# A change to a kernel

A Trainium2 kernel in raw Bass. Each change is traced through the code before it is run; then its result is given, and at the end why.

## The inputs

From the reference program:

~~~python
D_MODEL = 1024
BATCH = 1
SEQ = 512
DEPTH = 2
EPS = 1e-6
NEG_INF = -1e30
FORCED_SCORE = 1e9
NSA_HEADS = 8
NSA_KV_GROUPS = 2
NSA_HEAD_DIM = 64
CMP_BLOCK = 32
CMP_STRIDE = 16
CMP_HIDDEN = 256
SEL_BLOCK = 64
SEL_TOP_N = 16
WINDOW = 512
NSA_Q_BLOCK = 64
MLA_HEADS = 8
MLA_Q_RANK = 256
MLA_KV_RANK = 128
MLA_NOPE_DIM = 64
MLA_ROPE_DIM = 32
MLA_V_DIM = 64
ROPE_THETA = 10000.0
ATTN_Q_BLOCK = 128
REL_BUCKETS = 32
REL_MAX_DIST = 128
CONV_WIDTH = 3
D_FF = 2816
N_EXPERTS = 8
TOP_K = 2
D_FF_EXPERT = 1408
MOE_ROW_BLOCK = 256
NSA_Q_W = NSA_HEADS * NSA_HEAD_DIM
NSA_KV_W = NSA_KV_GROUPS * NSA_HEAD_DIM
NSA_GATE_W = NSA_HEADS * 3
EVEN_IN_SIZES = (NSA_Q_W,) + (NSA_KV_W,) * 6 + (NSA_GATE_W, MLA_Q_RANK, MLA_KV_RANK, MLA_ROPE_DIM)
EVEN_IN_W = sum(EVEN_IN_SIZES)
MIX_OUT_W = NSA_HEADS * NSA_HEAD_DIM + MLA_HEADS * MLA_V_DIM
DEPTH_2 = 1
CHUNK = 64
D_MIX = D_MODEL
LRU_WIDTH = D_MIX // 4
LRU_HEADS = 4
LRU_HEAD_DIM = LRU_WIDTH // LRU_HEADS
CONV_WIDTH_2 = 4
def setup_inputs(seed=0):
    out = dict(first_inputs(seed))
    for name, value in second_inputs(seed + 1).items():
        if name != "x":
            out[name + "_2"] = value
    return out
def setup_inputs(seed=0):
    import zlib
    import numpy as np
    out = dict(_drawn_inputs(seed))
    spreads = {}
    factors = {'nsa_q_norm': 6.854,
     'nsa_k_norm': 3.498,
     'mla_cq_norm': 3.376,
     'mla_ckv_norm': 3.224,
     'mla_q_norm': 4.216,
     'mla_k_norm': 4.639,
     'moe_b_router': 2.858,
     'norm1_g_2': 3.114,
     'lru_ba_2': 64.0,
     'lru_bx_2': 22.343,
     'lru_norm_g_2': 15.873,
     'fox_qnorm_g_2': 7.646,
     'fox_knorm_g_2': 7.891,
     'fox_norm_g_2': 14.781,
     'rwkv_w2_2': 8.0,
     'rwkv_a0_2': 5.802,
     'rwkv_kk_2': 145.45,
     'rwkv_ka_2': 6.065,
     'rwkv_ln_g_2': 33.444,
     'rwkv_ln_b_2': 35.089,
     'norm2_g_2': 3.843,
     'router_gb_2': 36.051,
     'router_eb_2': 37.465,
     'conv_b_2': 2.739}
    for name, (base, spread) in spreads.items():
        noise = np.random.default_rng([zlib.crc32(name.encode()), seed]).standard_normal(out[name].shape)
        drawn = base * np.exp(spread * noise) if base else spread * noise
        out[name] = jnp.asarray(drawn.astype(out[name].dtype))
    for name, factor in factors.items():
        out[name] = (out[name] * factor).astype(out[name].dtype)
    return out
~~~

## The kernel

This version passes the check below. Parts that the changes do not touch are left out, as marked.

~~~python
import math
from contextlib import ExitStack, contextmanager
import numpy as np
import concourse.bass as bass
from concourse import mybir
F32 = mybir.dt.float32
F32R = mybir.dt.float32r
ALU = mybir.AluOpType
ACT = mybir.ActivationFunctionType
AX = mybir.AxisListType
P = 128
SEQ, DM = 512, 1024
NT = SEQ // P
KD = DM // P
# ... lines 15 to 17 left out
def stage(nc, name, sems):
    handles = {s: nc.alloc_semaphore(f"{name}_{s}") for s in sems.split()}
    with nc.Block(name=name, no_gpsimd_drain=True) as block:
        yield block, handles
    nc.clear_and_free_semaphores(list(handles.values()))
    nc.all_engine_barrier(sem_only=True)
class Steps:
    def __init__(self, eng, sem):
        self.eng, self.sem, self.n = eng, sem, 0
    def __call__(self, ins):
        self.n += 1
        ins.then_inc(self.sem, 1)
# ... lines 30 to 43 stand in the diff
            @block.sync
            def _(sp):
# ... lines 46 to 53 stand in the diff
            for t in range(NT):
                nc.scalar.activation(xs[:, t], x[:, t], ACT.Copy, scale=ss[:, 3, t:t + 1]).then_inc(s["scaled"], 1)
            if ahead is not None:
# ... lines 57 to 67 stand in the diff
            if clear is not None:
                clear()
            if gain_loaded is not None:
                dve.wait_ge(*gain_loaded)
            for t in range(NT):
                dve.wait_ge(s["turned"], t + 1)
                for h in range(2):
                    g = bcast(gain[:, 4 * h:4 * h + 4].unsqueeze(2), [P, 4, P])
                    nc.vector.tensor_tensor(xnT[:, 4 * h:4 * h + 4, t * P:(t + 1) * P],
# ... lines 77 to 83 stand in the diff
                    ins = nc.tensor.transpose(PS[:, 2 * t + k // 4, (k % 4) * P:(k % 4 + 1) * P],
                                              xs[:, t].rearrange("p (m k) -> p k m", k=KD)[:, k], C.ident[:, :])
                ins.then_inc(s["turned"], 1)
# ... lines 87 to 99 stand in the diff
        @block.gpsimd
        def _(pool):
            constants(Steps(pool, s["made"]))
        def half(t, h):
# ... lines 104 to 112 stand in the diff
                act.wait_ge(s["turned"], t + 1)
                for h in ((0, 1) if t < 2 else (0,)):
                    ins = nc.scalar.activation(*half(t, h), ACT.Copy)
# ... lines 116 to 127 stand in the diff
            dve.wait_ge(s["rstd"], 1)
            dve.wait_ge(*loaded)
            for t in range(NT):
                nc.vector.scalar_tensor_tensor(out=xs[:, t], in0=x[:, t], scalar=ss[:, 3, t:t + 1], in1=gain,
                                               op0=ALU.mult, op1=ALU.mult).then_inc(s["scaled"], 1)
            for t in (2, 3):
                dve.wait_ge(s["turned"], t + 1)
                nc.vector.tensor_copy(*half(t, 1)).then_inc(s["placed_v"], 1)
            for a in range(2):
                dve.wait_ge(s["logit"], 2 * a + 2)
                nc.vector.tensor_copy(lg[:, 2 * a * P:(2 * a + 2) * P], PS[0:n, 6 + a, 0:2 * P]).then_inc(s["kept"], 1)
# ... lines 139 to 142 left out
        def _(pe):
# ... lines 144 to 151 left out
            def logits(t):
                pe.wait_ge(s["placed_a"], t + 1)
                if t >= 2:
                    pe.wait_ge(s["placed_v"], t - 1)
                for k in range(KD):
                    ins = nc.tensor.matmul(PS[0:n, 6 + t // 2, t % 2 * P:(t % 2 + 1) * P], w[:, k], xnT[:, k, t * P:(t + 1) * P], start=k == 0, stop=k == KD - 1)
                ins.then_inc(s["logit"], 1)
# ... lines 159 to 166 stand in the diff
                logits(t - 1)
            logits(NT - 1)
# ... lines 169 to 171 left out
def products(nc, C, name, jobs, ready=None, chained=False, loads=None):
    with stage(nc, name, "made taken steps") as (block, s):
        PS = C.PS
# ... lines 175 to 191 left out
            steps = Steps(dve, s["steps"])
# ... lines 193 to 199 left out
def norm_features(nc, C, name, groups, eps=EPS):
# ... lines 201 to 203 left out
    with ExitStack() as mem, stage(nc, name, "squared summed logged rstd steps normed") as (block, s):
        sq = mem.enter_context(nc.sbuf_tensor(name + "_sq", [P, 4, SEQ], F32))
        rs = mem.enter_context(nc.sbuf_tensor(name + "_rs", [P, 2 * B, SEQ], F32))
        tt = mem.enter_context(nc.sbuf_tensor(name + "_tt", [P, 2, SEQ], F32))
        ec = mem.enter_context(nc.sbuf_tensor(name + "_eps", [P, 1], F32))
        PS = C.PS
# ... lines 210 to 225 left out
                    nc.gpsimd.tensor_tensor(sq[rows, m % 4, 0:n], src, src, ALU.mult).then_inc(s["squared"], 1)
# ... lines 227 to 255 left out
            step = Steps(dve, s["steps"])
# ... lines 257 to 280 left out
def attention(nc, C, name, pairs, loads=None, beside=None):
# ... lines 282 to 289 left out
        PS = C.PS
# ... lines 291 to 387 left out
                nc.vector.tensor_tensor(at, at, bias[:, :, wb - w:wb], ALU.add).then_inc(s["biased"], 1)
# ... lines 389 to 423 left out
def split_product(nc, out, left, right, start, stop):
    (lh, ll), (rh, rl) = left, right
    nc.tensor.matmul(out, lh, rl, start=start, stop=False)
    nc.tensor.matmul(out, ll, rh, start=False, stop=False)
    return nc.tensor.matmul(out, lh, rh, start=False, stop=stop)
def low_alias(nc, name, shape):
    size = 4 * math.prod(shape[1:])
    return nc.alloc_sbuf_tensor_at(name, shape, F32R, offset=nc.sbuf_base - size)
def f32(ap):
    return ap.bitcast(F32)
def load_projection(sp, w, source, come, ks):
    for k in ks:
        sp.dma_start(w[k], source[:, k]).then_inc(come[k], 16)
def load_head_pairs(sp, w, source, come, ks):
    half = SEQ // HD // 2
    for k in ks:
# ... lines 440 to 447 stand in the diff
        outs = [(t, h) for t in range(NT) for h in range(2)]
# ... lines 449 to 473 stand in the diff
                dve.wait_ge(s["y_high"], k + 1)
                nc.vector.tensor_tensor(yL[:, k], yT[:, k], f32(yH[:, k]), ALU.subtract).then_inc(s["y_split"], 1)
                dve.wait_ge(s["w_high"], k + 1)
                nc.vector.tensor_tensor(wL[k], w[k], f32(wH[:, k]), ALU.subtract).then_inc(s["w_split"], 1)
# ... lines 478 to 484 stand in the diff
    with ExitStack() as mem, stage(nc, name, "made taken steps x_high x_split high split") as (block, s):
        if wH is None:
            wH = mem.enter_context(nc.sbuf_tensor(name + "_wH", [P, RH, KD, P], F32R))
        PS = C.PS
# ... lines 489 to 534 left out
            steps = Steps(dve, s["steps"])
# ... lines 536 to 558 left out
def gated_parts(nc, C, name, xnT, x, parts, F, wg, wu, wd):
# ... lines 560 to 567 left out
    with ExitStack() as mem:
        def sb(n, shape, dt=F32R):
            return mem.enter_context(nc.sbuf_tensor(name + n, shape, dt))
# ... lines 571 to 578 left out
        PS = C.PS
# ... lines 580 to 582 left out
        def first_pieces(sp):
            for c in range(UR):
                load_up(sp, 0, c)
        def first_high(act):
            for c in range(2):
# ... lines 588 to 594 stand in the diff
            def load_down(e, d):
# ... lines 596 to 608 left out
        def _(pe):
# ... lines 610 to 612 left out
            for e in range(parts):
# ... lines 614 to 624 left out
                for d in range(ND):
# ... lines 626 to 629 left out
                    for t in range(NT):
                        if c == 0:
                            pe.wait_ge(s["y_taken"], e * 8 + d // NF * NT + t + 1)
                        tok = slice(t * P, (t + 1) * P)
# ... lines 634 to 721 left out
class RouteTiles:
    def __init__(self, nc, mem, name, NC, NE, NW, OVER, V):
        def sb(n, shape, dt=F32):
            return mem.enter_context(nc.sbuf_tensor(name + n, shape, dt))
        self.nc, self.NE, self.CAP, self.OVER, self.NC, self.V = nc, NE, P + OVER, OVER, NC, V
# ... lines 727 to 731 left out
        self.x_come = nc.alloc_semaphore(name + "_x_come")
    def constants(self, mem, name, n):
        def sb(s, shape):
            return mem.enter_context(self.nc.sbuf_tensor(name + s, shape, F32))
        self.before, self.qi, self.slot, self.token = sb("_before", [P, P]), sb("_qi", [P, 16]), sb("_slot", [P, self.CAP]), mem.enter_context(self.nc.sbuf_tensor(name + "_token", [P, NT, 2], F32R))
# ... lines 737 to 755 left out
def plan_passes(nc, C, name, tiles, hits, token_rows, kept, pick, weigh, exps, busy, weights=None, token_weights=None, ring=None):
    Q, NC, NE, CAP, OVER, V = 16, len(hits), tiles.NE, tiles.CAP, tiles.OVER, tiles.V
    table, dests = tiles.table, tiles.dests
    def sb(n, shape, m):
        return m.enter_context(nc.sbuf_tensor(name + n, shape, F32))
# ... lines 761 to 769 left out
        PS = C.PS
# ... lines 771 to 816 left out
            step = Steps(dve, s["steps"])
# ... lines 818 to 918 left out
        self.loaded = [nc.alloc_semaphore(f"{name}_loaded{r}") for r in range(self.R)]
# ... lines 920 to 931 left out
        flat, come = self.w[:, i % self.R, 0:self.size(i)], self.loaded[i % self.R]
# ... lines 933 to 938 left out
        src = (self.wg if kind == "gate" else self.wu)(e, c)[:, n * self.HK:(n + 1) * self.HK]
# ... lines 940 to 948 left out
def sorted_passes(nc, C, name, x, xnT, ring, tiles, Q, NE, F, NW, OVER, V, least, weights, store_tile=None):
    table, dests, ids, x_come = tiles.table, tiles.dests, tiles.ids, tiles.x_come
    NF, HK, chunks, items = ring.NF, ring.HK, ring.chunks, ring.items
    R, AHEAD, CUT, size, w = ring.R, ring.AHEAD, ring.CUT, ring.size, ring.w
# ... lines 953 to 955 left out
    token_rows = C.token_rows[name]
# ... lines 957 to 964 left out
    after = lambda offset, last=NI - 1: {min(4 * c + offset, last): c for c in range(NC)}
# ... lines 966 to 979 left out
        def sb(n, shape, dt=F32R):
            return mem.enter_context(nc.sbuf_tensor(name + n, shape, dt))
        wH, wL = sb("_wH", [P, S, HK * 512]), sb("_wL", [P, S, HK * 512])
# ... lines 983 to 998 left out
        PS, used = C.PS, s["used"]
# ... lines 1000 to 1209 left out
                    nc.tensor.matmul(PS[:, 2 * t + half, :], M[:, t], OH[:, cols], start=False, stop=True).then_inc(s["summed"], 1)
# ... lines 1211 to 1306 left out
            step = Steps(dve, s["steps"])
# ... lines 1308 to 1325 left out
                    nc.vector.tensor_tensor(x[:, t], x[:, t], back[:, i % 4], ALU.add).then_inc(s["added"], 1)
# ... lines 1327 to 1406 left out
    C = Consts()
    C.PS = mem.enter_context(nc.psum_tensor("PS", [P, 8, 512], F32))
    C.ident = mem.enter_context(nc.sbuf_tensor("ident", [P, P], F32))
    C.ones = mem.enter_context(nc.sbuf_tensor("ones", [P, P], F32))
    C.ones64 = mem.enter_context(nc.sbuf_tensor("ones64", [P, P], F32))
    C.causal = mem.enter_context(nc.sbuf_tensor("causal", [P, P], F32))
    C.one = mem.enter_context(nc.sbuf_tensor("one", [P, 1], F32))
    C.root_of_one = mem.enter_context(nc.sbuf_tensor("root_of_one", [P, 1], F32))
    C.gains = mem.enter_context(nc.sbuf_tensor("gains", [P, 3, KD], F32))
    C.gains_come = nc.alloc_semaphore("gains_come")
# ... lines 1417 to 1500 left out
        def sb(name, shape, m=mem):
            return m.enter_context(nc.sbuf_tensor("ev_" + name, shape, F32))
        yT = sb("yT", [P, 8, SEQ])
        yL = low_alias(nc, "ev_yT_low", [P, 8, SEQ])
        front = sb("front", [P, 4, DM])
        frontL = low_alias(nc, "ev_front_low", [P, 4, DM])
# ... lines 1507 to 1509 left out
        come = [nc.alloc_semaphore(f"ev_wout{k}") for k in range(KD)]
# ... lines 1511 to 1517 left out
        ring = low_alias(nc, "ev_ring", [P, 2, KD, P])
        TcT = sb("TcT", [P, 2, SEQ])
        relb, none = sb("relb", [BUCKETS + 1, NH]), mem.enter_context(nc.sbuf_tensor("ev_none", [P, 32], U32))
        gx, gq, gk, gcq, gckv, gm = (sb(n, [P, w]) for n, w in (
            ("gx", KD), ("gq", 1), ("gk", 3), ("gcq", 2), ("gckv", 1), ("gm", 6)))
        loaded = {n: nc.alloc_semaphore("ev_loaded_" + n) for n in "gx small x0 x1 x2 x3 tables scratch bias zero w0 w1 w2 w3 w4 cmp mla rope".split()}
# ... lines 1524 to 1571 left out
                    ss = sb("ss", [P, 4, NT], m0)
# ... lines 1573 to 1622 left out
                        nc.vector.tensor_scalar(ss[:, 1], ss[:, 0], 1.0 / DM, EPS, ALU.mult, ALU.add).then_inc(s["mean"], 1)
# ... lines 1624 to 1642 left out
                            nc.tensor.matmul(PS[0:NH, 5 + i, :], relb[:, :], E[:, i * SEQ:(i + 1) * SEQ], start=True, stop=True)                                 .then_inc(s["made"], 1)
# ... lines 1644 to 1743 left out
        back = sb("wout", [P, 4, DM])
        backL = low_alias(nc, "ev_wout_low", [P, 4, DM])
# ... lines 1746 to 1754 left out
        sq = mem.enter_context(nc.sbuf_tensor("ev_hidden_sq", [P, len(srcs), SEQ], F32))
        rs = mem.enter_context(nc.sbuf_tensor("ev_hidden_rs", [FSUMS, SEQ], F32))
        tt = mem.enter_context(nc.sbuf_tensor("ev_hidden_tt", [FSUMS, SEQ], F32))
        both = mem.enter_context(nc.sbuf_tensor("ev_hidden_both", [P, SEQ], F32R))
        ec = mem.enter_context(nc.sbuf_tensor("ev_hidden_eps", [P, 1], F32))
        PS = C.PS
# ... lines 1761 to 1776 left out
            step = Steps(pool, s["made"])
# ... lines 1778 to 1844 left out
            step = Steps(dve, s["steps"])
# ... lines 1846 to 1871 left out
            nc.vector.tensor_tensor(both[low], rs[low], f32(both[low]), ALU.subtract).then_inc(s["rstd"], 1)
# ... lines 1873 to 1884 left out
        def sb(name, shape):
            return mem.enter_context(nc.sbuf_tensor("ev_cs_" + name, shape, F32))
        st, sc = sb("st", [P, 2, SEQ]), sb("sc", [P, 2, NT, 4, 32])
        sq, rs, tt, ec, m = sb("sq", [P, 64]), sb("rs", [P, 64]), sb("tt", [P, 64]), sb("ec", [P, 1]), sb("m", [P, 3, 32])
        PS = C.PS
# ... lines 1890 to 1904 left out
            nc.tensor.matmul(PS[:, 5, 0:64], C.ones64[:, :], sq[:, :], start=True, stop=True).then_inc(s["summed"], 1)
# ... lines 1906 to 1945 left out
            step = Steps(dve, s["steps"])
# ... lines 1947 to 1987 left out
        def sb(name, shape):
            return mem.enter_context(nc.sbuf_tensor("lh_" + name, shape, F32))
# ... lines 1990 to 2181 left out
def mixer_odd(nc, C, D, x, xnT):
    TAPS = 3
    with ExitStack() as mem:
        def sb(name, shape, m=mem):
            return m.enter_context(nc.sbuf_tensor("od_" + name, shape, F32))
# ... lines 2187 to 2189 left out
        front = sb("front", [P, 4, DM])
        frontL = low_alias(nc, "od_front_low", [P, 4, DM])
        come = [nc.alloc_semaphore(f"od_wout{k}") for k in range(KD)]
        wout = D["od_w_out"][0].rearrange("(k p) n -> p k n", p=P)
# ... lines 2194 to 2234 left out
        split_features(nc, C, "od_in", xnT, C.xL, xH, jobs, chained=True, loads=load_rest)
        memW.close()
# ... lines 2237 to 2243 stand in the diff
    step(nc.vector.tensor_reduce(top, scores, AX.X, ALU.max))
# ... lines 2245 to 2248 left out
def moe_top2(nc, C, D, x, xnT):
    NE, F = D["moe_w_gate"].shape[1], D["moe_w_gate"].shape[3]
    gv, uv = (D[n][0].rearrange("e (p k) f -> e p k f", k=KD) for n in ("moe_w_gate", "moe_w_up"))
    dv = D["moe_w_down"][0].rearrange("e (c p) d -> e p c d", p=P)
    cut = lambda v: lambda e, c: v[e][:, :, c * 512:min((c + 1) * 512, F)]
# ... lines 2254 to 2271 stand in the diff
                top_pair(nc, step, score[:, :, :], tiles, pair, one, two, rest, shape)
            def weigh(dve, step, s):
                nc.vector.tensor_tensor(pair[:, 3], pair[:, 2], pair[:, 0], ALU.subtract).then_inc(s["paired"], 1)
                dve.wait_ge(s["exped"], 1)
                step(nc.vector.tensor_scalar(pair[:, 1], pair[:, 4], 1.0, None, ALU.add))
                step(nc.vector.reciprocal(pair[:, 0], pair[:, 1]))
                step(nc.vector.tensor_tensor(pair[:, 2], pair[:, 4], pair[:, 0], ALU.mult))
# ... lines 2279 to 2289 stand in the diff
    F = D["ffn_w_gate"].shape[2] // parts
# ... lines 2291 to 2293 left out
def moe_groups(nc, C, D, x, xnT, store_tile):
    NE, F = D["exp_w_gate_2"].shape[1], D["exp_w_gate_2"].shape[3]
    NG = D["router_gw_2"].shape[2]
    PG = NE // NG
    gv, uv = (D[n][0].rearrange("(g h e) (p k) f -> g h p k e f", g=NG, h=2, k=KD) for n in ("exp_w_gate_2", "exp_w_up_2"))
    dv = D["exp_w_down_2"][0].rearrange("(g e) (c p) d -> g p (e c) d", g=NG, p=P)
# ... lines 2300 to 2316 stand in the diff
            chosen, w = sb("chosen", [P, NT, NG, PG], front), sb("w", [P, NT, PG], front)
            one, two, rest = (sb(n, [P, NT, PG], front) for n in ("one", "two", "rest"))
            pair = sb("pair", [P, 5, NT], front)
# ... lines 2320 to 2342 left out
            def exps(act, s):
                act.wait_ge(s["paired"], 1)
# ... lines 2345 to 2354 stand in the diff
CHUNK = 64
# ... lines 2356 to 2363 left out
def second_inputs(nc, C, D, xnT, xH, win, W, WL, wfl, loaded, pieces, small, smalls, cols, taps, wa, wx, xa, ga, fq, fq_even, fk, fk_even, fv, fl, pm, yT, decay):
    xL, PS = C.xL, C.PS
    RH, NF, NV = 3, 4, NT + 1
# ... lines 2367 to 2376 left out
    with ExitStack() as mem, stage(nc, "s_in", sems) as (block, s):
        def sb(n, shape, dt=F32):
            return mem.enter_context(nc.sbuf_tensor("s_in_" + n, shape, dt))
        wH = sb("wH", [P, RH, KD, P], F32R)
        xc, r, i_, la, h = (sb(n, [P, 2, SEQ]) for n in ("xc", "r", "i", "la", "h"))
        lc, lf, ones_row = sb("lc", [P, 6, 2]), sb("lf", [8, SEQ]), sb("one_row", [8, SEQ])
        sq, rs, tt, ec = sb("sq", [P, 4, SEQ]), sb("rs", [P, 4, SEQ]), xa[:, :, 0:SEQ], sb("eps", [P, 1])
# ... lines 2384 to 2388 left out
        def weights(j):
# ... lines 2390 to 2535 left out
        def _(dve):
# ... lines 2537 to 2653 left out
                if j == 17:
                    newton((8,), LW)
# ... lines 2656 to 2668 stand in the diff
            cols[n] = sb(n, [P, w])
        taps = sb("taps", [P, 4, 2])
# ... lines 2671 to 2679 left out
        come = [nc.alloc_semaphore(f"s_wout{k}") for k in range(KD)]
        wout = D["w_out_2"][0].rearrange("(k p) n -> p k n", p=P)
        wouts, woutsL = [fox[:, k] for k in range(KD)], [foxL[:, k] for k in range(KD)]
# ... lines 2683 to 2698 left out
        with ExitStack() as memW:
# ... lines 2700 to 2702 left out
            def clear():
# ... lines 2704 to 2707 left out
            def first_pieces(sp):
# ... lines 2709 to 2717 left out
        At, Bt, Kt, Rt, al, gl, bonus, rs, eLx, enL, eL = (
            memF.enter_context(nc.sbuf_tensor("rw_" + n, [P, 2, SEQ], F32)) for n in
            ("At", "Bt", "Kt", "Rt", "al", "gl", "bonus", "rs", "eLx", "enL", "eL"))
        masks, ocol, ec = sb("rw_masks", [P, 6, P], memF), sb("rw_ocol", [P, 2], memF), sb("rw_eps", [P, 1], memF)
        with ExitStack() as m:
# ... lines 2723 to 2727 left out
            for m in range(4):
                pairs.append(dict(q=[fq_even[:, m], fq[:, m]], k=[fk_even[:, m], fk[:, m]],
                                  v=lambda kb, n, m=m: fv[:, kb, (2 * m + n) * HD:(2 * m + n + 1) * HD], bias=causal, gate=None, first=None,
                                  start=True, stop=True, rows=[slice(n * HD, (n + 1) * HD) for n in range(2)], out=yT[:, 2 + m]))
# ... lines 2732 to 2738 stand in the diff
class ThirdBranch:
    sems = "shifted mixed kk first_low gates opened summed_low glc rooted cum past grown unit scaled_b affine keyed bonused bonus_sum bonus_done steps_d steps_a steps_p squared normsum nlog nroot"
    def __init__(self, nc, C, pm, cols, low, yT, At, Bt, Kt, Rt, al, gl, bonus, rs, eLx, enL, eL, restart, ocol, ec, shift, loaded):
# ... lines 2742 to 2896 left out
def rwkv(nc, C, D, yT, xnT, pm, cols, prep, spare, At, Bt, Kt, Rt, al, gl, bonus, eLx, enL, eL, masks):
    PR, HH = 2, 4
    with ExitStack() as mem:
        def sb(name, shape, m=mem):
            return m.enter_context(nc.sbuf_tensor("rw_" + name, shape, F32))
        p = pm[:, :, 1:]
        with ExitStack() as m:
# ... lines 2904 to 3029 left out
            with stage(nc, "rw_chunks", "made taken_v taken_a opened steps_v states_made states rows_made rows outs_made outs") as (block, s):
# ... lines 3031 to 3098 left out
                def _(dve):
# ... lines 3100 to 3109 left out
                    for c in range(7):
                        dve.wait_ge(s["states_made"], c + 1)
                        end = (c + 1) * CHUNK - 1
                        for hp in range(2):
                            nc.vector.tensor_tensor(S[half(hp), c + 1], PS[half(hp), slot[c % 2] + hp, 0:P].rearrange("p (b d) -> p b d", b=2),
                                                    bcast(eL[half(hp), :, end:end + 1], [HD, PR, HD]), ALU.mult).then_inc(s["states"], 1)
                        if c % 2 or c == 6:
                            t = c // 2
# ... lines 3118 to 3129 stand in the diff
        ec = sb("eps", [P, 2])
        PS = C.PS
# ... lines 3132 to 3137 stand in the diff
        @block.tensor
        def _(pe):
            def product(n, k):
                t, h = outs[n]
                tok, cols_ = slice(t * P, (t + 1) * P), slice(h * 512, (h + 1) * 512)
                return split_product(nc, PS[:, n, :], (yH[:, k, tok], yL[:, k, tok]), (wH[:, k, cols_], wL[k][:, cols_]), k == 0, k == KD - 1)
# ... lines 3144 to 3166 left out
        def _(act):
# ... lines 3168 to 3180 left out
            for i in range(2):
                act.wait_ge(s["summed"], i + 1)
                nc.scalar.activation(rs[:, i], PS[:, 6 + i, :], ACT.Ln, bias=ec[:, 0:1], scale=1.0 / HD).then_inc(s["logged"], 1)
            for i in range(2):
                act.wait_ge(s["logged"], i + 2)
# ... lines 3186 to 3191 stand in the diff
            def low(k):
                dve.wait_ge(s["y_high"], k + 1)
                nc.vector.tensor_tensor(yL[:, k], yT[:, k], f32(yH[:, k]), ALU.subtract).then_inc(s["y_split"], 1)
                dve.wait_ge(s["w_high"], k + 1)
# ... lines 3196 to 3225 left out
            for i in range(2):
                dve.wait_ge(s["biased"], i + 1)
                nc.vector.tensor_tensor(yT[:, 6 + i], centred[:, i], gl[:, i], ALU.mult).then_inc(s["gated"], 1)
            for k in (5, 6, 7):
                low(k)
# ... lines 3231 to 3237 stand in the diff
             "ones_row": lambda: np.ones((1, NH), np.float32), "wkv_masks": wkv_masks, "chunk_restart": chunk_restart}
def two_blocks(nc, D, out):
    stored = nc.alloc_semaphore("out_stored")
    with ExitStack() as mem:
        x = mem.enter_context(nc.sbuf_tensor("x", [P, NT, DM], F32))
        xnT = mem.enter_context(nc.sbuf_tensor("xnT", [P, KD, SEQ], F32))
# ... lines 3244 to 3249 stand in the diff
        C.slots = {n: dram(n + "_slots", [a, 1], U32) for n, a in most.items()}
        C.made_rows = {n: dram(n + "_made", [a, DM]) for n, a in most.items()}
        C.token_rows = {n: dram(n + "_tokens", [SEQ, DM]) for n in most}
# ... lines 3253 to 3263 stand in the diff
                sp.wait_ge(stored, 16 * NT)
# ... lines 3265 to 3277 left out
~~~

## The check

Each version is built for the chip and then run in the instruction-level simulator with its race detector on. The run must end, and the outputs must be finite and agree with the reference within bounds. A version can fail by a data race, a semaphore race, a deadlock, NaN or inf, wrong values, a read of memory that it has not written, or a refusal by the build. The simulator fills memory that was never written with NaN and refuses most reads of bytes that still belong to an earlier tile.

## Change 1, to the kernel above

~~~diff
--- before.py
+++ after.py
@@ -30,14 +30,14 @@
         self.eng.wait_ge(self.sem, self.n)
 def bcast(ap, shape):
     return ap.to_broadcast(shape)
-def keep_awake(nc, C):
-    for _ in range(24):
+def keep_awake(nc, C, n=24):
+    for _ in range(n):
         nc.tensor.transpose(C.PS[:, 7, 0:P], C.ident[:, :], C.ident[:, :])
 def stay_busy(nc, C, n, bank=7):
     for _ in range(n):
         nc.tensor.matmul(C.PS[:, bank, 0:P], C.ident[:, :], C.ones[:, :], start=True, stop=True)
-def norm_transpose(nc, C, x, gain, xnT, xs, name, loads=None, gain_loaded=None, clear=None, ahead=None):
-    with ExitStack() as mem, stage(nc, name, "squared_a squared_v mean root rstd scaled turned placed") as (block, s):
+def norm_transpose(nc, C, x, gain, xnT, xs, name, loads=None, gain_loaded=None, clear=None, ahead=None, squared=False):
+    with ExitStack() as mem, stage(nc, name, "squared_a squared_v summed mean root rstd scaled turned placed") as (block, s):
         ss = mem.enter_context(nc.sbuf_tensor(name + "_ss", [P, 4, NT], F32))
         PS = C.PS
         if loads is not None:
@@ -46,8 +46,9 @@
                 loads(sp)
         @block.scalar
         def _(act):
-            for t in (0, 1):
-                nc.scalar.activation(xs[:, t], x[:, t], ACT.Square, accum_out=ss[:, 0, t:t + 1]).then_inc(s["squared_a"], 1)
+            if not squared:
+                for t in (0, 1):
+                    nc.scalar.activation(xs[:, t], x[:, t], ACT.Square, accum_out=ss[:, 0, t:t + 1]).then_inc(s["squared_a"], 1)
             act.wait_ge(s["mean"], 1)
             nc.scalar.activation(ss[:, 2], ss[:, 1], ACT.Sqrt).then_inc(s["root"], 1)
             act.wait_ge(s["rstd"], 1)
@@ -57,11 +58,15 @@
                 ahead(act)
         @block.vector
         def _(dve):
-            for t in (2, 3):
-                nc.vector.tensor_tensor_reduce(out=xs[:, t], in0=x[:, t], in1=x[:, t], scale=1.0, scalar=0.0, op0=ALU.mult,
-                                               op1=ALU.add, accum_out=ss[:, 0, t:t + 1]).then_inc(s["squared_v"], 1)
-            dve.wait_ge(s["squared_a"], 2)
-            dve.wait_ge(s["squared_v"], 2)
+            if squared:
+                nc.vector.tensor_tensor(ss[:, 0], C.square_sums[:, 0], C.square_sums[:, 1], ALU.add).then_inc(s["summed"], 1)
+                dve.wait_ge(s["summed"], 1)
+            else:
+                for t in (2, 3):
+                    nc.vector.tensor_tensor_reduce(out=xs[:, t], in0=x[:, t], in1=x[:, t], scale=1.0, scalar=0.0, op0=ALU.mult,
+                                                   op1=ALU.add, accum_out=ss[:, 0, t:t + 1]).then_inc(s["squared_v"], 1)
+                dve.wait_ge(s["squared_a"], 2)
+                dve.wait_ge(s["squared_v"], 2)
             nc.vector.tensor_scalar(ss[:, 1], ss[:, 0], 1.0 / DM, EPS, ALU.mult, ALU.add).then_inc(s["mean"], 1)
             dve.wait_ge(s["root"], 1)
             nc.vector.reciprocal(ss[:, 3], ss[:, 2]).then_inc(s["rstd"], 1)
@@ -77,7 +82,7 @@
                                             PS[:, 2 * t + h].rearrange("p (k c) -> p k c", k=4), g, ALU.mult).then_inc(s["placed"], 1)
         @block.tensor
         def _(pe):
-            keep_awake(nc, C)
+            keep_awake(nc, C, 10 if squared else 24)
             for t in range(NT):
                 pe.wait_ge(s["scaled"], t + 1)
                 for k in range(KD):
@@ -87,13 +92,14 @@
             pe.wait_ge(s["placed"], 1)
             stay_busy(nc, C, 12, 0)
 def norm_route(nc, C, name, x, xs, xnT, gain, w, bias, score, n, loads, loaded, rows_kept, kept, constants):
-    with ExitStack() as mem, stage(nc, name, "squared_a squared_v mean root rstd scaled turned placed_a placed_v logit kept by_token made") as (block, s):
+    with ExitStack() as mem, stage(nc, name, "summed mean root rstd scaled turned placed_a placed_v logit kept by_token made") as (block, s):
         ss = mem.enter_context(nc.sbuf_tensor(name + "_ss", [P, 4, NT], F32))
         lg = mem.enter_context(nc.sbuf_tensor(name + "_lg", [n, SEQ], F32))
         PS = C.PS
         @block.sync
         def _(sp):
-            loads(sp)
+            if loads is not None:
+                loads(sp)
             for t in range(NT):
                 sp.wait_ge(s["scaled"], t + 1)
                 sp.dma_start(rows_kept[t * P:(t + 1) * P], xs[:, t]).then_inc(kept, 16)
@@ -104,9 +110,6 @@
             return xnT[:, 4 * h:4 * h + 4, t * P:(t + 1) * P], PS[:, 2 * (t % 3) + h].rearrange("p (k c) -> p k c", k=4)
         @block.scalar
         def _(act):
-            for t in (0, 1):
-                nc.scalar.activation(xnT[:, 2 * t:2 * t + 2].rearrange("p a b -> p (a b)"), x[:, t], ACT.Square,
-                                     accum_out=ss[:, 0, t:t + 1]).then_inc(s["squared_a"], 1)
             act.wait_ge(s["mean"], 1)
             nc.scalar.activation(ss[:, 2], ss[:, 1], ACT.Sqrt).then_inc(s["root"], 1)
             for t in range(NT):
@@ -116,12 +119,8 @@
                 ins.then_inc(s["placed_a"], 1)
         @block.vector
         def _(dve):
-            for t in (2, 3):
-                nc.vector.tensor_tensor_reduce(out=xnT[:, 2 * t:2 * t + 2].rearrange("p a b -> p (a b)"), in0=x[:, t], in1=x[:, t],
-                                               scale=1.0, scalar=0.0, op0=ALU.mult, op1=ALU.add,
-                                               accum_out=ss[:, 0, t:t + 1]).then_inc(s["squared_v"], 1)
-            dve.wait_ge(s["squared_a"], 2)
-            dve.wait_ge(s["squared_v"], 2)
+            nc.vector.tensor_tensor(ss[:, 0], C.square_sums[:, 0], C.square_sums[:, 1], ALU.add).then_inc(s["summed"], 1)
+            dve.wait_ge(s["summed"], 1)
             nc.vector.tensor_scalar(ss[:, 1], ss[:, 0], 1.0 / DM, EPS, ALU.mult, ALU.add).then_inc(s["mean"], 1)
             dve.wait_ge(s["root"], 1)
             nc.vector.reciprocal(ss[:, 3], ss[:, 2]).then_inc(s["rstd"], 1)
@@ -159,8 +158,7 @@
             def by_token(t):
                 pe.wait_ge(s["kept"], t // 2 + 1)
                 return nc.tensor.transpose(PS[:, 2, t * n:(t + 1) * n], lg[:, t * P:(t + 1) * P], C.ident[0:n, 0:n])
-            keep_awake(nc, C)
-            stay_busy(nc, C, 16)
+            keep_awake(nc, C, 10)
             turn(0)
             for t in range(1, NT):
                 turn(t)
@@ -440,8 +438,27 @@
         for n in range(2):
             head = k + n * half
             sp.dma_start(w[k][n * HD:(n + 1) * HD], source[head * HD:(head + 1) * HD]).then_inc(come[k], 16)
-def add_projection(nc, C, name, yT, yL, w, wL, x, source, come, early, paired=()):
-    with ExitStack() as mem, stage(nc, name, "y_high w_high y_split w_split made") as (block, s):
+def router_tensors(nc, C, mem, name, logits):
+    C.route_gain = mem.enter_context(nc.sbuf_tensor(name + "_gain", [P, DM], F32))
+    C.route_w = mem.enter_context(nc.sbuf_tensor(name + "_w_router", [P, KD, logits], F32))
+    C.route_b = mem.enter_context(nc.sbuf_tensor(name + "_b_router", [P, logits], F32))
+    return DM + (KD + 1) * logits
+def router_tensors_at(nc, C, base, name, logits):
+    C.route_gain = nc.alloc_sbuf_tensor_at(name + "_gain", [P, DM], F32, offset=base)
+    C.route_w = nc.alloc_sbuf_tensor_at(name + "_w_router", [P, KD, logits], F32, offset=base + 4 * DM)
+    C.route_b = nc.alloc_sbuf_tensor_at(name + "_b_router", [P, logits], F32, offset=base + 4 * (DM + KD * logits))
+    return DM + (KD + 1) * logits
+def load_router(sp, C, gain, weights, come):
+    sp.dma_start(C.route_gain[:, :], gain.partition_broadcast(P).rearrange("p a n -> p (a n)")).then_inc(come, 16)
+    a = 0
+    for w, b in weights:
+        n = w.shape[2]
+        sp.dma_start(C.route_w[:, :, a:a + n], w[0].rearrange("(p k) n -> p k n", k=KD)).then_inc(come, 16)
+        sp.dma_start(C.route_b[:, a:a + n], b.partition_broadcast(P).rearrange("p a n -> p (a n)")).then_inc(come, 16)
+        a += n
+def add_projection(nc, C, name, yT, yL, w, wL, x, source, come, early, paired=(), ahead=None):
+    EARLY, LATE = range(KD - 2), range(KD - 2, KD)
+    with ExitStack() as mem, stage(nc, name, "y_high w_high y_split w_split made added") as (block, s):
         yH = mem.enter_context(nc.sbuf_tensor(name + "_yH", [P, KD, SEQ], F32R))
         wH = mem.enter_context(nc.sbuf_tensor(name + "_wH", [P, KD, DM], F32R))
         PS = C.PS
@@ -449,25 +466,38 @@
         @block.sync
         def _(sp):
             load_projection(sp, w, source, come, range(early, KD))
+            if ahead is not None:
+                ahead(sp)
         @block.scalar
         def _(act):
             for k in range(KD):
                 nc.scalar.activation(yH[:, k], yT[:, k], ACT.Copy).then_inc(s["y_high"], 1)
                 act.wait_ge(come[k], 32 if k in paired else 16)
                 nc.scalar.activation(wH[:, k], w[k], ACT.Copy).then_inc(s["w_high"], 1)
+            for n, (t, h) in enumerate(outs):
+                act.wait_ge(s["added"], n + 1)
+                nc.scalar.activation(PS[:, n, :], x[:, t, h * 512:(h + 1) * 512], ACT.Square, accum_out=C.square_sums[:, h, t:t + 1])
             nc.scalar.activation(C.root_of_one[:, :], C.one[:, :], ACT.Sqrt)
         @block.tensor
         def _(pe):
             stay_busy(nc, C, 12)
-            for k in range(KD):
+            def product(n, k):
+                t, h = outs[n]
+                tok, cols = slice(t * P, (t + 1) * P), slice(h * 512, (h + 1) * 512)
+                return split_product(nc, PS[:, n, :], (yH[:, k, tok], yL[:, k, tok]), (wH[:, k, cols], wL[k][:, cols]),
+                                     k == 0, k == KD - 1)
+            for k in EARLY:
                 pe.wait_ge(s["y_split"], k + 1)
                 pe.wait_ge(s["w_split"], k + 1)
-                for n, (t, h) in enumerate(outs):
-                    tok, cols = slice(t * P, (t + 1) * P), slice(h * 512, (h + 1) * 512)
-                    ins = split_product(nc, PS[:, n, :], (yH[:, k, tok], yL[:, k, tok]), (wH[:, k, cols], wL[k][:, cols]),
-                                        k == 0, k == KD - 1)
-                    if k == KD - 1:
-                        ins.then_inc(s["made"], 1)
+                for n in range(len(outs)):
+                    product(n, k)
+            for k in LATE:
+                pe.wait_ge(s["y_split"], k + 1)
+                pe.wait_ge(s["w_split"], k + 1)
+            for n in range(len(outs)):
+                for k in LATE:
+                    ins = product(n, k)
+                ins.then_inc(s["made"], 1)
         @block.vector
         def _(dve):
             for k in range(KD):
@@ -478,7 +508,7 @@
             for n, (t, h) in enumerate(outs):
                 dve.wait_ge(s["made"], n + 1)
                 dst = x[:, t, h * 512:(h + 1) * 512]
-                nc.vector.tensor_tensor(dst, PS[:, n, :], dst, ALU.add)
+                nc.vector.tensor_tensor(dst, PS[:, n, :], dst, ALU.add).then_inc(s["added"], 1)
 def split_features(nc, C, name, xnT, xL, xH, jobs, plain=(), chained=False, loads=None, wH=None):
     RH = 2
     NP = len(plain)
@@ -588,7 +618,7 @@
                 act.wait_ge(ups[c], 32)
                 nc.scalar.activation(upH[:, c], up[:, c], ACT.Copy)
         norm_transpose(nc, C, x, C.gains[:, 0], xnT, hT[:, 0:8].rearrange("p (t a) b -> p t (a b)", a=2), name + "_norm",
-                       first_pieces, (C.gains_come, 48), ahead=first_high)
+                       first_pieces, (C.gains_come, 48), ahead=first_high, squared=True)
         block, s = mem.enter_context(stage(nc, name, sems))
         @block.sync
         def _(sp):
@@ -2237,7 +2267,8 @@
         back = sb("wout", [P, 4, DM])
         backL = low_alias(nc, "od_wout_low", [P, 4, DM])
         add_projection(nc, C, "od_out", yT, yL, [t[:, k] for t in (front, back) for k in range(4)],
-                       [t[:, k] for t in (frontL, backL) for k in range(4)], x, wout, come, 4)
+                       [t[:, k] for t in (frontL, backL) for k in range(4)], x, wout, come, 4,
+                       ahead=lambda sp: load_router(sp, C, D["od_ffn_norm"], [(D["moe_w_router"], D["moe_b_router"])], C.moe_loaded))
         nc.clear_and_free_semaphores(list(loaded.values()) + come)
         nc.all_engine_barrier(sem_only=True)
 def first_max(nc, step, scores, index, low, top, at, hit, shape):
@@ -2254,18 +2285,13 @@
     with ExitStack() as mem:
         def sb(name, shape, m=mem):
             return m.enter_context(nc.sbuf_tensor("moe_" + name, shape, F32))
-        loaded, kept = nc.alloc_semaphore("moe_loaded"), nc.alloc_semaphore("moe_kept")
+        kept = nc.alloc_semaphore("moe_kept")
         ring = ExpertWeights(nc, mem, "moe_pass", F, cut(gv), cut(uv), lambda e: dv[e], 0)
         tiles = RouteTiles(nc, mem, "moe_plan", 2, NE, 0, 32, 5)
         one, two, pair = sb("one", [P, NT, NE]), sb("two", [P, NT, NE]), sb("pair", [P, 5, NT])
         with ExitStack() as front:
-            wr, br, score = sb("wr", [P, KD, NE], front), sb("br", [P, NE], front), sb("score", [P, NT, NE], front)
-            xs, gx = sb("xs", [P, NT, DM], front), sb("gx", [P, DM], front)
-            def loads(sp):
-                for dst, src in ((gx[:, :], D["od_ffn_norm"].partition_broadcast(P).rearrange("p a n -> p (a n)")),
-                                 (wr[:, :, :], D["moe_w_router"][0].rearrange("(p k) n -> p k n", k=KD)),
-                                 (br[:, :], D["moe_b_router"].partition_broadcast(P).rearrange("p a n -> p (a n)"))):
-                    sp.dma_start(dst, src).then_inc(loaded, 16)
+            score = sb("score", [P, NT, NE], front)
+            xs = sb("xs", [P, NT, DM], front)
             rest, shape = sb("rest", [P, NT, NE], front), [P, NT, NE]
             constants = tiles.constants(front, "moe_plan", NE)
             def pick(step):
@@ -2279,11 +2305,11 @@
             def exps(act, s):
                 act.wait_ge(s["paired"], 1)
                 nc.scalar.activation(pair[:, 4], pair[:, 3], ACT.Exp).then_inc(s["exped"], 1)
-            norm_route(nc, C, "moe_norm", x, xs, xnT, gx[:, :], wr, br[:, :], score, NE, loads, (loaded, 48), C.token_rows["moe_pass"], kept, constants)
+            norm_route(nc, C, "moe_norm", x, xs, xnT, C.route_gain[:, :], C.route_w[:, :, 0:NE], C.route_b[:, 0:NE], score, NE, None, (C.moe_loaded, 48), C.token_rows["moe_pass"], kept, constants)
             Q = plan_passes(nc, C, "moe_plan", tiles, [one, two], C.token_rows["moe_pass"], kept, pick, weigh, exps, (10, 16, 16), ring=ring)
         w1, w2 = pair[:, 0], pair[:, 2]
         sorted_passes(nc, C, "moe_pass", x, xnT, ring, tiles, Q, NE, F, 0, 32, 5, 8, (w1, w2))
-        nc.clear_and_free_semaphores([loaded, kept, tiles.x_come, *ring.loaded])
+        nc.clear_and_free_semaphores([kept, tiles.x_come, *ring.loaded])
         nc.all_engine_barrier(sem_only=True)
 def ffn(nc, C, D, x, xnT):
     parts = 2
@@ -2300,17 +2326,13 @@
     with ExitStack() as mem:
         def sb(name, shape, m=mem):
             return m.enter_context(nc.sbuf_tensor("hm_" + name, shape, F32))
-        loaded, kept = nc.alloc_semaphore("hm_loaded"), nc.alloc_semaphore("hm_kept")
+        kept = nc.alloc_semaphore("hm_kept")
         ring = ExpertWeights(nc, mem, "hm_pass", PG * F, lambda e, c: gv[e, c], lambda e, c: uv[e, c], lambda e: dv[e], PG)
         tiles = RouteTiles(nc, mem, "hm_plan", 1, NG, PG, 0, 0)
         with ExitStack() as front:
-            wr, br, score = sb("wr", [P, KD, NG + NE], front), sb("br", [P, NG + NE], front), sb("score", [P, NT, NG + NE], front)
-            xs, gx = sb("xs", [P, NT, DM], front), sb("gx", [P, DM], front)
+            score = sb("score", [P, NT, NG + NE], front)
+            xs = sb("xs", [P, NT, DM], front)
             def loads(sp):
-                sp.dma_start(gx[:, :], D["norm2_g_2"].partition_broadcast(P).rearrange("p a n -> p (a n)")).then_inc(loaded, 16)
-                for w, b, a, n in (("router_gw_2", "router_gb_2", 0, NG), ("router_ew_2", "router_eb_2", NG, NE)):
-                    sp.dma_start(wr[:, :, a:a + n], D[w][0].rearrange("(p k) n -> p k n", k=KD)).then_inc(loaded, 16)
-                    sp.dma_start(br[:, a:a + n], D[b].partition_broadcast(P).rearrange("p a n -> p (a n)")).then_inc(loaded, 16)
                 ring.first(sp, 0)
             constants = tiles.constants(front, "hm_plan", NG)
             group, ex, sel, t = sb("group", [P, NT, NG], front), sb("ex", [P, NT, NG], front), sb("sel", [P, NT, PG], front), sb("t", [P, 4, NT], front)
@@ -2345,10 +2367,10 @@
                 nc.scalar.activation(ex[:, :, :], ex[:, :, :], ACT.Exp).then_inc(s["exped"], 1)
                 act.wait_ge(s["paired"], 2)
                 nc.scalar.activation(pair[:, 4], pair[:, 3], ACT.Exp).then_inc(s["exped"], 1)
-            norm_route(nc, C, "hm_norm", x, xs, xnT, gx[:, :], wr, br[:, :], score, NG + NE, loads, (loaded, 80), C.token_rows["hm_pass"], kept, constants)
+            norm_route(nc, C, "hm_norm", x, xs, xnT, C.route_gain[:, :], C.route_w[:, :, 0:NG + NE], C.route_b[:, 0:NG + NE], score, NG + NE, loads, (C.hm_loaded, 80), C.token_rows["hm_pass"], kept, constants)
             Q = plan_passes(nc, C, "hm_plan", tiles, [group], C.token_rows["hm_pass"], kept, pick, weigh, exps, (5, 4, 20), w[:, :, :], C.token_weights)
         sorted_passes(nc, C, "hm_pass", x, xnT, ring, tiles, Q, NG, PG * F, PG, 0, 0, NG, None, store_tile)
-        nc.clear_and_free_semaphores([loaded, kept, tiles.x_come, *ring.loaded])
+        nc.clear_and_free_semaphores([kept, tiles.x_come, *ring.loaded])
         nc.all_engine_barrier(sem_only=True)
 LW, FW, RW = 256, 512, 256
 XA0, GA0, FQ0, FK0, FV0, FL0, PC0, IN_W = 0, 256, 512, 1024, 1536, 2048, 2056, 2952
@@ -2656,13 +2678,14 @@
             for half in range(2):
                 nc.vector.scalar_tensor_tensor(out=yT[:, half], in0=ga[:, half], scalar=cols["lng"][:, half:half + 1], in1=rs[:, 0],
                                                op0=ALU.mult, op1=ALU.mult)
-def mixer_second(nc, C, D, x, xnT):
+def mixer_second(nc, C, D, x, xnT, router_size):
     with ExitStack() as mem:
         def sb(name, shape, m=mem):
             return m.enter_context(nc.sbuf_tensor("s_" + name, shape, F32))
+        pm = sb("pm", [P, 7, SEQ + 1])
+        assert router_size <= 7 * (SEQ + 1)
         yT = sb("yT", [P, 8, SEQ])
         yL = low_alias(nc, "s_yT_low", [P, 8, SEQ])
-        pm = sb("pm", [P, 7, SEQ + 1])
         cols = {}
         for n, w in (("lng", 2), ("cb", 2), ("ba", 2), ("bx", 2), ("lam", 2), ("fqg", 1), ("fkg", 1), ("fng", 4),
                      ("mu", 7), ("w0", 2), ("a0", 2), ("kk", 2), ("ka", 2), ("rk", 2), ("rlg", 2), ("rlb", 2), ("fb", 1)):
@@ -2732,7 +2755,8 @@
             attention(nc, C, "s_fox", pairs, lambda sp, s: prep.sync(sp, s, masks, D), prep)
         spare = [t.rearrange("p t (h c) -> p t h c", h=4) for t in (fq, fk, fk_even, fv)]
         rwkv(nc, C, D, yT, xnT, pm, cols, prep, spare, At, Bt, Kt, Rt, al, gl, bonus, eLx, enL, eL, masks)
-        end_and_project(nc, C, yT, yL, wouts, woutsL, x, wout, come, At, Bt, Kt, Rt, eL, bonus, gl, cols)
+        end_and_project(nc, C, yT, yL, wouts, woutsL, x, wout, come, At, Bt, Kt, Rt, eL, bonus, gl, cols,
+                        lambda sp: load_router(sp, C, D["norm2_g_2"], [(D["router_gw_2"], D["router_gb_2"]), (D["router_ew_2"], D["router_eb_2"])], C.hm_loaded))
         memF.close()
         nc.clear_and_free_semaphores(list(loaded.values()) + come)
         nc.all_engine_barrier(sem_only=True)
@@ -3118,12 +3142,12 @@
                             dve.wait_ge(s["rows_made"], t + 1)
                             nc.vector.tensor_tensor(rows4(SA, t), bank_view(PS[:, slot[2]:slot[2] + 2, :], HD), rows4(AZ, t)[:, :, :, HD:P],
                                                     ALU.add).then_inc(s["rows"], 1)
-def end_and_project(nc, C, yT, yL, w, wL, x, source, come, o, centred, sq, rs, tt, bonus, gl, cols):
+def end_and_project(nc, C, yT, yL, w, wL, x, source, come, o, centred, sq, rs, tt, bonus, gl, cols, ahead):
     GN = 64e-5
     LATE = (6, 7)
     EARLY = range(6)
     outs = [(t, h) for t in range(NT) for h in range(2)]
-    with ExitStack() as mem, stage(nc, "s_out", "meant centred squared summed logged rstd steps normed biased gated y_high w_high y_split w_split made") as (block, s):
+    with ExitStack() as mem, stage(nc, "s_out", "meant centred squared summed logged rstd steps normed biased gated y_high w_high y_split w_split made added") as (block, s):
         def sb(n, shape, dt=F32):
             return mem.enter_context(nc.sbuf_tensor("s_out_" + n, shape, dt))
         yH, wH = sb("yH", [P, KD, SEQ], F32R), sb("wH", [P, KD, DM], F32R)
@@ -3132,6 +3156,7 @@
         @block.sync
         def _(sp):
             load_projection(sp, w, source, come, range(KD))
+            ahead(sp)
         @block.gpsimd
         def _(pool):
             nc.gpsimd.memset(ec[:, :], GN).then_inc(s["logged"], 1)
@@ -3186,6 +3211,9 @@
                 nc.scalar.activation(rs[:, i], rs[:, i], ACT.Exp, scale=-0.5).then_inc(s["rstd"], 1)
             for k in range(3, KD):
                 high(k)
+            for n, (t, h) in enumerate(outs):
+                act.wait_ge(s["added"], n + 1)
+                nc.scalar.activation(PS[:, n, :], x[:, t, h * 512:(h + 1) * 512], ACT.Square, accum_out=C.square_sums[:, h, t:t + 1])
             nc.scalar.activation(C.root_of_one[:, :], C.one[:, :], ACT.Sqrt)
         @block.vector
         def _(dve):
@@ -3231,7 +3259,7 @@
             for n, (t, h) in enumerate(outs):
                 dve.wait_ge(s["made"], n + 1)
                 dst = x[:, t, h * 512:(h + 1) * 512]
-                nc.vector.tensor_tensor(dst, PS[:, n, :], dst, ALU.add)
+                nc.vector.tensor_tensor(dst, PS[:, n, :], dst, ALU.add).then_inc(s["added"], 1)
 CONSTANTS = {"bucket_table": bucket_table, "rope_table": rope_tables, "rope_spread": rope_spread,
              "head_pick": sums_twice, "head_spread": spread_twice,
              "norm_sums": norm_sums, "norm_spread": norm_spread,
@@ -3244,6 +3272,7 @@
         xL = low_alias(nc, "xnT_low", [P, KD, SEQ])
         C = make_consts(nc, mem)
         C.xL = xL
+        C.square_sums = xnT[:, 0, 0:2 * NT].rearrange("p (h t) -> p h t", h=2)
         def dram(name, shape, dt=F32):
             return nc.dram_tensor(name, shape, dt, kind="Internal").ap()
         most = {"moe_pass": 15 * 160 + 32, "hm_pass": 8 * P}
@@ -3253,11 +3282,18 @@
         C.token_weights = dram("hm_pass_token_weights", [SEQ, 4])
         mixer_even(nc, C, D, x, xnT)
         ffn(nc, C, D, x, xnT)
-        mixer_odd(nc, C, D, x, xnT)
-        moe_top2(nc, C, D, x, xnT)
-        mixer_second(nc, C, D, x, xnT)
-        moe_groups(nc, C, D, x, xnT, lambda sp, t: sp.dma_start(out[0, t * P:(t + 1) * P], x[:, t]).then_inc(stored, 16))
-        nc.clear_and_free_semaphores([C.gains_come])
+        C.moe_loaded, C.hm_loaded = nc.alloc_semaphore("moe_router_loaded"), nc.alloc_semaphore("hm_router_loaded")
+        with ExitStack() as router:
+            router_tensors(nc, C, router, "moe", D["moe_w_router"].shape[2])
+            mixer_odd(nc, C, D, x, xnT)
+            moe_top2(nc, C, D, x, xnT)
+        logits = D["router_gw_2"].shape[2] + D["router_ew_2"].shape[2]
+        size = router_tensors_at(nc, C, nc.sbuf_base, "hm", logits)
+        mixer_second(nc, C, D, x, xnT, size)
+        with ExitStack() as router:
+            router.enter_context(nc.sbuf_tensor("hm_router_space", [P, size], F32))
+            moe_groups(nc, C, D, x, xnT, lambda sp, t: sp.dma_start(out[0, t * P:(t + 1) * P], x[:, t]).then_inc(stored, 16))
+        nc.clear_and_free_semaphores([C.gains_come, C.moe_loaded, C.hm_loaded])
         with nc.Block(name="store", no_gpsimd_drain=True) as block:
             @block.sync
             def _(sp):
~~~

### Trace

1. The diff, hunk by hunk.
 - `keep_awake` takes a count n, on bank 7.
 - `norm_transpose` gains `squared`, semaphore `summed`, and skips its squares when set; its warm-up becomes 10.
 - `norm_route` drops its squares, reads `C.square_sums`, and makes `loads` optional.
 - `router_tensors`, `router_tensors_at` and `load_router` are new.
 - `add_projection` gains `ahead`, semaphore `added`, an EARLY/LATE product order, and eight ScalarE squares into PSUM banks 0 to 7 with accumulators into `C.square_sums`.
 - `ffn`'s norm uses `squared=True`.
 - `mixer_odd`, `moe_top2` and `moe_groups` move the router loads.
 - `mixer_second` allocates `pm` first; `end_and_project` gets `ahead`, `added` and the same squares.
 - `two_blocks` sets `C.square_sums` in `xnT[:, 0, 0:8]`, and makes semaphores and router tensors.

2. Shape of the sums. `xnT[:, 0, 0:2 * NT]` is [128, 8], rearranged "(h t)" with h=2 to [128, 2, 4]. `C.square_sums[:, h, t:t + 1]` is [128, 1]; `[:, 0]` and `[:, 1]` are [128, 4], as is `ss[:, 0]`. The add gives row sums over both 512-halves. `tensor_scalar(ss[:, 1], ss[:, 0], 1.0 / DM, EPS, ...)` then reads them after `wait_ge(s["summed"], 1)`. Values agree with the removed 1024-wide squares.

3. Who else touches `xnT[:, 0, 0:8]` between projection and norm? In `add_projection` the operands are yT, yL, w, wL, x and its own yH and wH. But the low aliases sit just below `nc.sbuf_base`: `low_alias` uses `offset=nc.sbuf_base - size`, overlaying the tensor allocated last. `xL = low_alias(nc, "xnT_low", [P, KD, SEQ])` overlays `xnT` itself, and C.xL is used by `split_features` in the input projection, before. `yL` overlays yT: alias of `[P, 8, SEQ]` directly after `yT = sb("yT", ...)`. In `mixer_second`, `pm` moves before yT, and `yL` still follows yT immediately, so the alias stays on yT. `frontL` follows `front`. Those hold.

4. Does xnT get read as a live value at projection time? In `mixer_second`, `rwkv` takes xnT, in an earlier stage. `end_and_project`'s argument list has no xnT: `(nc, C, yT, yL, wouts, woutsL, x, wout, come, At, Bt, Kt, Rt, eL, bonus, gl, cols, ...)`. At, Bt, Kt, Rt come from `memF`. No conflict there.

5. Inside `norm_transpose`, the sums are read before `mean`, and xnT is overwritten by `placed` writes that come after `mean`, `root`, `rstd`, `scaled`, `turned`. VectorE reads the sums at `summed`, waited. In `norm_route` ScalarE writes `xnT[:, 0:4, 0:128]` only after `turned`, likewise behind `summed` by the mean chain. `constants(Steps(pool, s["made"]))` writes tile tensors. `ring.first(sp, 0)` writes ring tensors allocated in `mem`. Closed.

6. Squares into PSUM. `act.wait_ge(s["added"], n + 1)`: `added` is incremented by VectorE's add that reads PS bank n, which itself waited `made` n+1. VectorE then goes to bank n+1 while ScalarE writes bank n: different banks. TensorE: does it still write bank n? `made` n comes from the last matmul of bank n in LATE order. For n=0: k=6, 7 complete, with stop at k=7; nothing later on bank 0. Bank 7: `stay_busy(nc, C, 12)` writes bank 7 before everything. So TensorE and ScalarE are on different banks. The output dtype is fp32, 512 elements, one bank; legal. ScalarE reads x slice written by the add, ordered by `added`.

7. Accumulation order. EARLY k=0..5 with n=0..7 inside, start at k=0. Bank groups are open in eight distinct banks, one per bank; then LATE k=6, 7 per n. Each `start` clears only its bank, as the Trainium skill's PSUM page states. `ins.then_inc` is the last of k=7. Eight increments, waits to 8. y_split/w_split reach 8 each through the printed VectorE loop of k. The ScalarE order: all high copies first, then squares; VectorE needs w_high up to 8 before the adds. No cycle: ScalarE waits `added` after all copies were issued.

8. Does any stage after read bank 0..7 racing with ScalarE's squares? The stage end is a Block exit, semaphore clear and `all_engine_barrier(sem_only=True)`. The squares carry no increment. The last square is followed on ScalarE by `nc.scalar.activation(C.root_of_one..., Sqrt)`, also with no increment, which existed before. Does a sem-only barrier order completion? The accumulators are read in the next stage by VectorE with no semaphore wait. In the passing code the final `tensor_tensor(dst, PS...)` had no increment and x is read by ScalarE in the next stage, with only the Block exit between. `no_gpsimd_drain=True` names GpSimd only, which implies other engines drain at block end. So cross-stage ordering by the Block exit is relied upon for VectorE to ScalarE, and the same exit covers ScalarE to VectorE.

9. Same-engine neighbours: eight squares write distinct accumulators and distinct banks; no RAW among them.

10. `ffn` squared: `norm_transpose` writes nothing to `ss[:, 0]` otherwise. Before ffn, `mixer_even` projects; is it by `add_projection`? Lines 1746 to 1754 are left out, where `back` and `backL` at 1743 precede it, as in mixer_odd. `add_projection` writes the sums unconditionally, so the call fills them. Whether `gated_parts` is reached only from ffn is not printed, but `parts` suits ffn. `add_projection` with mixer_even's `low` copies: the call omits `ahead`, default None.

11. Router tensors for moe. `router_tensors` allocates before `mixer_odd`, live through both. Bytes: 4·(1024+9·8)=4384 per partition during `mixer_odd`. Is there space? Totals in mixer_odd are not formable from the printed lines. In `moe_top2` the same bytes left `front` (wr, br, gx), but persist now through `sorted_passes`, which runs after `front` closes. Growth there is 4384 bytes, total not formable.

12. Semaphore counts: moe: gain 16 + one pair 32 = 48, waited 48. hm: 16 + 64 = 80, waited 80. `C.moe_loaded` and `C.hm_loaded` are allocated once, cleared at the end. The DMAs run on SP after projection loads, cross a stage boundary, waited by VectorE `dve.wait_ge(*loaded)` before gain. The router weights w are read on TensorE after `placed_a`, whose chain runs through `scaled`, behind the VectorE wait; ordered. br is read on VectorE, whose reading lies behind as well. `ss` is unaffected.

13. hm placement. `router_tensors_at(nc, C, nc.sbuf_base, ...)` places at base; `pm` is then the first allocation in mixer_second, at the same base. size = 1024 + 9·(NG+NE) floats; pm has 3591, asserted. So the loads overwrite pm during `end_and_project`. Is pm still read then? Its uses `p = pm[:, :, 1:]` in rwkv and ThirdBranch's prep precede; end_and_project takes no pm. `cols` are separate allocations. Closed.

14. Does an engine allocate between? `hm_router_space` of size floats at the same base in the ExitStack, after mixer_second's mem closes, so the space is reserved during moe_groups. The base equals nc.sbuf_base again, if the stack returns to it. `router_tensors` stack closes before the base is taken. Alignment: offsets base+4096, multiples of 4. The alias idiom `alloc_sbuf_tensor_at` already serves `low_alias`, with the race detector on addresses.

15. Does simulator refuse reading `C.route_*` as another tile's? `low_alias` tensors are written and read under their own names, and router tensors likewise: DMA writes under route names, reads under the same. The later `hm_router_space` is never written; allocation alone occupies bytes. Whether allocation poisons the bytes in simulation is unprinted; allocation is a build-time act in raw Bass.

16. `norm_route` PE: `keep_awake(nc, C, 10)` on bank 7, PS banks 6 and 7 for logits on the same engine in order; fine. `stay_busy` removal loses only warm-up. First `keep_awake` on bank 7 against ScalarE's last square of bank 7: separated by the block exit of step 8.

17. Weighing. The riskiest new access is VectorE's read of `C.square_sums` in a later stage, closed by the Block exit and `nc.all_engine_barrier(sem_only=True)`; next is the DMA over pm, closed by the finished rwkv stage and the reserved space. Remaining doubt lies in SBUF space in left-out lines. The forecast is a pass.

Verdict before the run: it passes the check (chance of passing: 77 in 100).

### Result

The version passed the check.

## Why change 1 passed

A near version read memory that it had not written, or went out of bounds:

~~~text
RuntimeError: Attempt to read data for sbuf tensor hm_gain (id: 266) accessed memory that's potentially conflicting with
  - hm_early_gain (line 442, 
~~~

From that version to this one:

~~~diff
--- before.py
+++ after.py
@@ -443,4 +443,9 @@
     C.route_w = mem.enter_context(nc.sbuf_tensor(name + "_w_router", [P, KD, logits], F32))
     C.route_b = mem.enter_context(nc.sbuf_tensor(name + "_b_router", [P, logits], F32))
+    return DM + (KD + 1) * logits
+def router_tensors_at(nc, C, base, name, logits):
+    C.route_gain = nc.alloc_sbuf_tensor_at(name + "_gain", [P, DM], F32, offset=base)
+    C.route_w = nc.alloc_sbuf_tensor_at(name + "_w_router", [P, KD, logits], F32, offset=base + 4 * DM)
+    C.route_b = nc.alloc_sbuf_tensor_at(name + "_b_router", [P, logits], F32, offset=base + 4 * (DM + KD * logits))
     return DM + (KD + 1) * logits
 def load_router(sp, C, gain, weights, come):
@@ -3284,9 +3289,8 @@
             moe_top2(nc, C, D, x, xnT)
         logits = D["router_gw_2"].shape[2] + D["router_ew_2"].shape[2]
-        with ExitStack() as router:
-            size = router_tensors(nc, C, router, "hm_early", logits)
+        size = router_tensors_at(nc, C, nc.sbuf_base, "hm", logits)
         mixer_second(nc, C, D, x, xnT, size)
         with ExitStack() as router:
-            router_tensors(nc, C, router, "hm", logits)
+            router.enter_context(nc.sbuf_tensor("hm_router_space", [P, size], F32))
             moe_groups(nc, C, D, x, xnT, lambda sp, t: sp.dma_start(out[0, t * P:(t + 1) * P], x[:, t]).then_inc(stored, 16))
         nc.clear_and_free_semaphores([C.gains_come, C.moe_loaded, C.hm_loaded])
~~~

The change could most easily have broken where the router data for `moe_groups` is loaded one stage early. `load_router` writes `C.route_gain`, `C.route_w` and `C.route_b` during `end_and_project`, and `norm_route` reads them after `mixer_second` has freed its memory.

In this version one set of handles serves both ends. `router_tensors_at(nc, C, nc.sbuf_base, "hm", logits)` makes them once, the DMA writes under those names, and the norm reads under them. `hm_router_space` only holds the bytes during `moe_groups` and is never accessed.

The near version called `router_tensors` twice, as "hm_early" and again as "hm". The second call rebound the handles. The load therefore wrote `hm_early_gain`, and the read went to `hm_gain`, a new tensor whose memory the message reports as potentially conflicting with the earlier one. The message names exactly that pair: a read of `hm_gain` conflicting with `hm_early_gain`. The rule, from the message, is that for most reads in the simulator SBUF data must be read through the tensor under which it was written, even at an equal address.

Overlaying `pm` is safe because `pm` is now allocated first at that base, `assert router_size <= 7 * (SEQ + 1)` bounds the overlay, and `end_and_project` takes no `pm`. On a chip the same bytes would likely have been read correctly (not run).

The trace in hindsight. Steps 13 to 15 decided it; step 15 states the name rule that the near version broke, though it left allocation's effect open.

Step 8 is unsupported in one clause: "which implies other engines drain at block end" is inferred from a flag's name; no printed line shows it. The pass settles that cross-stage read for the simulator only.

Step 9 omits a neighbour, among others: the `root_of_one` activation follows the squares; it touches neither the sums nor PSUM. Step 10 misplaces `back` and `backL`: they are lines 1744 and 1745, and line 1743 is left out.

Recounted and right: 4·(1024+72)=4384 bytes, 48 and 80 on the load semaphores, 7·513=3591.

Steps 10 and 11 rested on left-out lines (`mixer_even`'s projection, space); the pass settles both. Step 13's statement that `pm`'s uses precede rests partly on left-out `ThirdBranch` lines.

To carry over. When a load is moved ahead of the scope that reads it, check that the write and the read go through the same tensor handle, not merely the same address, and that the earlier owner of those bytes has finished its last access.
